# A change to a kernel

A Trainium2 kernel in raw Bass. Each change is traced through the code before it is run; then its result is given, and at the end why.

## The inputs

From the reference program:

~~~python
D_MODEL = 1024
BATCH = 1
SEQ = 512
DEPTH = 1
CHUNK = 64
Q_BLOCK = 128
EPS = 1e-6
DIFF_HEADS = 8
DIFF_DH = 64
DIFF_W = DIFF_HEADS * 2 * DIFF_DH
CH_HEADS = 8
CH_DH = 64
CH_W = CH_HEADS * CH_DH
CH_LEFT = 8
REL_CLIP = 128
PEER_HEADS = 8
PEER_NKEYS = 128
PEER_NEXP = PEER_NKEYS * PEER_NKEYS
PEER_DKEY = 128
PEER_TOPK = 16
PEER_BLOCK = 128
IN_SIZES = (DIFF_W, DIFF_W, DIFF_W, CH_W, CH_W, CH_W, D_MODEL, D_MODEL)
IN_COLS = sum(IN_SIZES)
IN_SPLITS = tuple(int(s) for s in np.cumsum(IN_SIZES)[:-1])
DEPTH_2 = 2
N_META = 16
N_MIXERS = 3
LEAD_PAD = (-N_META) % CHUNK
RMS_EPS = 1e-6
D_FF = 4 * D_MODEL
GDN_QK_HEADS = 8
GDN_V_HEADS = 16
GDN_HEAD_DIM = 128
GDN_CONV = 4
GDN_QK_DIM = GDN_QK_HEADS * GDN_HEAD_DIM
GDN_V_DIM = GDN_V_HEADS * GDN_HEAD_DIM
GDN_CONV_DIM = 2 * GDN_QK_DIM + GDN_V_DIM
GDN_IN = GDN_CONV_DIM + GDN_V_DIM + 2 * GDN_V_HEADS
MLSTM_HEADS = 8
MLSTM_QK_DIM = D_MODEL // 2
MLSTM_V_DIM = D_MODEL
MLSTM_DQK = MLSTM_QK_DIM // MLSTM_HEADS
def setup_inputs(seed=0):
    out = dict(first_inputs(seed))
    for name, value in second_inputs(seed + 1).items():
        if name != "x":
            out[name + "_2"] = value
    return out
def setup_inputs(seed=0):
    import zlib
    import numpy as np
    out = dict(_drawn_inputs(seed))
    spreads = {}
    factors = {'b_gate': 8.0,
     'diff_lk1': 2.774,
     'diff_lq2': 2.903,
     'diff_subln_w': 4.244,
     'chunk_rel_bias': 6.502,
     'norm2_w': 8.0,
     'peer_u': 2.943,
     'gdn_norm_2': 4.399,
     'mlstm_norm_2': 27.931,
     'ffn_norm_2': 3.299}
    for name, (base, spread) in spreads.items():
        noise = np.random.default_rng([zlib.crc32(name.encode()), seed]).standard_normal(out[name].shape)
        drawn = base * np.exp(spread * noise) if base else spread * noise
        out[name] = jnp.asarray(drawn.astype(out[name].dtype))
    for name, factor in factors.items():
        out[name] = (out[name] * factor).astype(out[name].dtype)
    return out
~~~

## The kernel

This version passes the check below. Parts that the changes do not touch are left out, as marked.

~~~python
from contextlib import ExitStack
import itertools
import math
import numpy as np
import concourse.bass as bass
from concourse import mybir
ALU = mybir.AluOpType
ACT = mybir.ActivationFunctionType
F32 = mybir.dt.float32
F32R = mybir.dt.float32r
U32 = mybir.dt.uint32
AX = mybir.AxisListType.X
# ... lines 13 to 15 left out
AHEAD = 24
HELD = 6
ONEHOT = 3.1
NROW = 128
A0, NT = 16 + NROW, 512 - NROW
ROWS_EARLY = 32
# ... lines 22 to 55 left out
        self.engine, self.ins, self.by = engine, ins, by
    def then_inc(self, name, *key):
        s = self.engine.signals
        if self.ins is None:
            s.count(name, key, self.by, self.engine.name)
        else:
            self.ins.then_inc(s.sem(name), self.by)
class Engine:
# ... lines 64 to 66 left out
    def wait_ge(self, name, *key):
        if self.q is None:
            return
        v = self.signals.value[name, key]
        sem = SHARED.get(name, name)
        if v > self.seen.get(sem, 0):
            self.q.wait_ge(self.signals.sem(sem), v)
            self.seen[sem] = v
    def mm(self, out, l, r, start=True, stop=True):
        return Issued(self, self.q and self.q.matmul(out, l, r, start=start, stop=stop), 1)
# ... lines 77 to 95 left out
    def copy(self, out, in_):
        return self.act(out, in_, ACT.Copy)
# ... lines 98 to 110 left out
    def tcopy(self, out, in_):
        return Issued(self, self.q and self.q.tensor_copy(out, in_), 1)
    def reduce(self, out, in_, op):
        return Issued(self, self.q and self.q.tensor_reduce(out=out, in_=in_, op=op, axis=AX), 1)
    def max8(self, out, in_):
        return Issued(self, self.q and self.q.max(out, in_), 1)
    def max_index(self, out, vals, in_):
        return Issued(self, self.q and self.q.max_index(out, vals, in_), 1)
    def match_replace(self, out, vals, in_):
        return Issued(self, self.q and self.q.match_replace(
            out=out, in_to_replace=vals, in_values=in_, imm_value=-3.0e38), 1)
# ... lines 122 to 139 left out
        self.bufs, self.at, self.slot, self.before = bufs, {}, {}, {}
# ... lines 141 to 144 left out
    def take(self, key, below=99):
        assert self.can(below), ("no buffer has been given back", key)
        assert key not in self.at, key
        n = next(n for n, (j, _) in enumerate(self.free) if j < below)
        j, given = self.free.pop(n)
        self.at[key], self.slot[key], self.before[key] = self.bufs[j], j, given
        if self.last is not None:
            self.before[key] = self.last.get(self.bufs[j], ())
        return self.bufs[j]
    def place(self, key, buf, *given):
        self.at[key], self.before[key] = buf, given
    def give(self, key, *given):
        if key not in self.slot:
            return
        j = self.slot[key]
        self.free.append((j, given))
        if self.last is not None:
            self.last[self.bufs[j]] = given
def clear(engine, ring, key):
    for signal in ring.before[key]:
        engine.wait_ge(*signal)
    return ring.at[key]
def weave(main, side):
    for k in side:
        for _ in range(k):
            next(main, None)
    for _ in main:
        pass
def merge(*streams):
    live = [[0, i, steps, n] for i, (steps, n) in enumerate(streams)]
    while live:
        live.sort(key=lambda s: (s[0] / s[3], s[1]))
        for s in live:
            k = next(s[2], None)
            if k is None:
                live.remove(s)
                break
            if k:
                s[0] += k
                break
        else:
            raise AssertionError("every stream waits")
def expert_pairs():
    return [(g, g + 1) for i in range((32 - AHEAD) // 2) for g in (AHEAD + 2 * i, 6 * i, 6 * i + 2, 6 * i + 4)]
def plan():
# ... lines 190 to 205 left out
    pairs = expert_pairs()
# ... lines 207 to 253 left out
        self.ring, self.weights, self.x, self.width, self.needs = ring, weights, x, width, needs
# ... lines 255 to 258 left out
def build(nc, X, out, scratch, scratch2, scratch3):
    ctx = ExitStack()
    with ctx:
# ... lines 262 to 264 left out
        ctx.enter_context(nc.sbuf_tensor("slab", [128, NCOL + 16], F32))
        PS = [ctx.enter_context(nc.psum_tensor(f"bank{i}", [128, 512], F32))[:, :] for i in range(8)]
        top = [0]
        n_alloc = [0]
        def alloc(name, *dims, dt=F32):
            n = int(np.prod(dims))
            o = top[0]
            top[0] += n
            assert top[0] <= NCOL, (name, top[0], NCOL)
            n_alloc[0] += 1
            a = nc.alloc_sbuf_tensor_at(f"{name}_{n_alloc[0]}", [128, n], dt, offset=base_at + 4 * o,
                                        align_bytes=4)[:, :]
            if len(dims) == 2:
                return a.rearrange("p (a b) -> p a b", a=dims[0])
            if len(dims) == 3:
                return a.rearrange("p (a b c) -> p a b c", a=dims[0], b=dims[1])
            return a
# ... lines 282 to 284 left out
        def do(kind, *args):
            ORDER.append((kind, args))
# ... lines 287 to 337 left out
        def slab(name, i):
            if not ready:
                send()
                prepare()
            n = ready.pop(0)
            assert (SLABS[n].name, SLABS[n].i) == (name, i), (SLABS[n].name, SLABS[n].i, name, i)
            return n
        def done_with(n, g):
            WS.give(n, ("dense", g))
            prepare()
        GROUPS = []
        def group(ring, weights, x, width, needs=None, pieces=None):
            g = len(GROUPS)
            ring.take(("g", g))
            GROUPS.append(Group(ring, weights, x, width, needs or (lambda k: ()), pieces or [len(weights)]))
            return g
        def dense(g):
            n = len(GROUPS[g].weights)
            for k in range(n):
                do("dense", g, k)
                if k < n - 1:
                    yield 1
        def dense_together(gs):
            for k in range(8):
                for g in gs:
                    do("dense", g, k)
# ... lines 364 to 366 left out
        def given_back(g, *signal):
            GROUPS[g].ring.give(("g", g), signal)
        def by_slab(n, o=0):
            return [(n, o + k) for k in range(8 - o)]
# ... lines 371 to 391 left out
        PD = banks(0, 1, 2)
        PA = banks(3, 4, 5, 6, 7)
        def of_x(a, b):
            return lambda k: (XH[:, k, a:b], XL[:, k, a:b])
# ... lines 396 to 478 left out
        TILES = [(u, i) for u in range(12) for i in range(4)]
        def of(h, l, a=0, b=512):
# ... lines 481 to 530 left out
        def weigh(u, i):
# ... lines 532 to 543 left out
        def values(u, i):
# ... lines 545 to 568 left out
        def attend(first, last):
            for j in range(first, last):
                done, rest = (TILES[x] if 0 <= x < 48 else None for x in (j - 2, j - 1))
# ... lines 572 to 622 left out
        top[0] = att_base
# ... lines 624 to 661 left out
        top[0] = base
        AF = Ring([alloc("af", NT) for _ in range(4)])
        xn2 = normed("norm2", [(16, 528)])
        tt_at = top[0]
        TT_ = alloc("tt", 3, NT)
        IDX, GT, HID, GA = (alloc(n, 128) for n in ("idx", "gt", "hid", "ga"))
        NEUR = {}
        def neurons_ahead(first, last):
            for j in range(first, last):
                s = slab("u", j)
                g = NEUR[j] = group(PD, by_slab(s), of_x(A0, 528), NT)
                yield from dense(g)
                done_with(s, g)
                AF.take(j)
                do("spill", j)
                given_back(g, "gelu", j)
                AF.give(j, (f"spill{AF.slot[j]}", j))
                yield 1
        FS_FIRST = alloc("fs", 4, NT)
        GB_AT = top[0]
        GBR = Ring([alloc("gb", 128, 32) for _ in range(2)])
        QP_AT = top[0]
        QP = alloc("qp", 8, 512)
# ... lines 685 to 708 stand in the diff
        ABF = alloc("abf", 2, 128)
        TK = alloc("tk", 3, 128)
        RS = alloc("rs", 16)
        iota = CS["iota"]
        select_done = (("tt", 3),)
        g_done = (("g_out0", NT // 32 - 2), ("g_out1", NT // 32 - 1))
        stage_end = top[0]
        top[0] = QP_AT
# ... lines 717 to 722 stand in the diff
        ends = top[0]
        top[0] = S_AT
        ROWS_A = Ring([alloc("row", 1024) for _ in range(4)], given=select_done + (("dot", ROWS_EARLY - 1),))
        assert top[0] <= ends
        top[0] = ends
# ... lines 728 to 731 left out
        top[0] = max(top[0], stage_end)
        XT = alloc("xt", 1024)
        top[0] = GB_AT
        ROWS_E = Ring([alloc("row", 1024) for _ in range(4)])
        top[0] = GB_AT
        AA_BUFS += [alloc2("aa", 4, NT) for _ in range(2)]
        FS = Ring([FS_FIRST, alloc("fs", 4, NT)])
        row_bufs += [alloc("row", 1024) for _ in range(4)]
        assert top[0] <= S_AT
        for top[0] in (sq_at, rt_at, tt_at):
# ... lines 742 to 745 left out
        for n in range(128 + ROWS_EARLY):
# ... lines 747 to 752 left out
        def rows(first, last):
            ring, _ = row_of(first)
            ahead = len(ring.bufs) - 1
# ... lines 756 to 781 left out
        def select():
            def scores_of(tl, s):
                for hh in range(2):
                    PA.take(("ks", tl, s, hh))
                    do("key_scores", tl, s, hh)
                    PA.give(("ks", tl, s, hh), ("ss", tl, s, hh))
            def weights_out(tl):
                PA.take(("tk", tl))
                do("weights_out", tl)
                PA.give(("tk", tl), ("tt", tl))
            def x_rows(half):
                PA.take(("xt", half))
                do("x_rows", half)
                PA.give(("xt", half), ("xt", half))
            early = rows(0, ROWS_EARLY)
            def some_early(tl, n):
                for _ in range(n if tl else 0):
                    if next(early, None):
# ... lines 800 to 810 stand in the diff
                        scores_of(tl + 1, s)
                    yield from some_early(tl, 2)
                if tl > 1:
                    weights_out(tl - 1)
                do("pairs", tl)
                do("top16", tl, 2)
                yield 20
                yield from some_early(tl, 2)
                do("picked", tl)
# ... lines 820 to 826 stand in the diff
                    for half in range(2):
                        x_rows(half)
                    next(early)
                    continue
                do("weights", tl)
                yield 3
            yield from some_early(3, ROWS_EARLY)
            yield 2
            weights_out(3)
            yield 3
            more = rows(ROWS_EARLY, ROWS_FIRST)
            next(more)
            for tb in range(NT // 32):
                G_MEM["gb"].take(tb)
                for q8 in range(4):
# ... lines 842 to 847 left out
                    if q8 % 2:
                        next(more, None)
                    yield ONEHOT
                    G_MEM["o1"].give((tb, q8), ("ohmm", tb, q8, 1))
                    G_MEM["o2"].give((tb, q8), ("ohmm", tb, q8, 1))
# ... lines 853 to 860 stand in the diff
            if g < AHEAD:
                FS.take(g)
                do("fetch", g)
        def weighted(g):
# ... lines 865 to 874 left out
        def neurons(g, js):
            if 0 in js:
                AA.take(g)
            for j in js:
                s = slab("u", g * 4 + j)
                d = NEUR[g * 4 + j] = group(PD, by_slab(s), of_x(A0, 528), NT)
# ... lines 881 to 890 left out
        pairs = expert_pairs()
        order = [g for pair in pairs for g in pair]
        def back(m, side, lo):
            a, b = pairs[m]
            g = pairs[m][side]
            for q in (lo // 2, lo // 2 + 1):
                s = slab("v", 4 * g + q)
                for db in (2 * q, 2 * q + 1):
                    ws = [(s, 4 * (db % 2) + j) for j in range(4)]
# ... lines 900 to 921 left out
        more = rows(ROWS_FIRST, 256)
# ... lines 923 to 979 left out
        top[0] = base
# ... lines 981 to 987 left out
        def ffn(layer):
# ... lines 989 to 999 left out
            for half in range(2):
                for fbs in [(0, 1, 2)] + [(fb,) for fb in range(3, 16)]:
                    ss = [slab(f"up{layer}", 16 * half + fb) for fb in fbs]
# ... lines 1003 to 1015 left out
                for fb in range(8):
                    ws = [slab(f"down{layer}", 4 * fb + 2 * half + q) for q in range(2)]
# ... lines 1018 to 1035 left out
        def last_outputs(layer, names, xs, signal, ring, third=iter(())):
            ws = [slab(*n) for n in names]
# ... lines 1038 to 1093 left out
        QS = Ring([QK[:, i, :, :] for i in (1, 3)])
        KS = Ring([QK[:, i, :, :] for i in (0, 2, 4)])
# ... lines 1096 to 1114 left out
        top[0] = work
# ... lines 1116 to 1120 left out
        top[0] = bb_at
# ... lines 1122 to 1124 left out
        top[0] = gdn_end
# ... lines 1126 to 1163 left out
        def dense_gdn(t):
# ... lines 1165 to 1231 left out
            if 0 <= p < 7:
                while p not in out_ready:
                    yield 0
                ws = [slab("gdn_out", 2 * p + e) for e in range(2)]
# ... lines 1236 to 1405 left out
        top[0] = base
# ... lines 1407 to 1424 left out
        top[0] = work
# ... lines 1426 to 1429 left out
        top[0] = work
        last_h = alloc("ogh", 2, 528, dt=F32R)
        top[0] = work + 2 * 1152
        last_l = alloc("ogl", 2, 528, dt=F32R)
        OX1.place(3, (last_h, last_l), ("mo", 2, 8))
        top[0] = ml_end
# ... lines 1436 to 1464 left out
        def dense_ml(t):
            for p, ns in ((t, (0, 1, 2, 3)), (t - 1, (4, 5))):
# ... lines 1467 to 1476 left out
                if p == 0 and ns[0] == 0:
                    ss = [slab("w_ml", n) for n in range(3)]
# ... lines 1479 to 1499 left out
            if 0 <= p < 3:
                while p not in out1_ready:
                    yield 0
                ws = [slab("ml_out", 2 * p + e) for e in range(2)]
# ... lines 1504 to 1655 left out
        def pe_program(pe):
# ... lines 1657 to 1663 left out
            def dense(g, k):
                G = GROUPS[g]
                if k == 0:
                    clear(pe, G.ring, ("g", g))
                out = PS[G.ring.at["g", g]][:, 0:G.width]
                n, ko = G.weights[k]
                s, (hi, lo) = SLABS[n], WS.at[n]
                pe.wait_ge("w_lo_" + s.lo, n, ko // s.parts * s.parts)
                for signal in G.needs(k):
                    pe.wait_ge(*signal)
                xh, xl = G.x(k)
                last = k == len(G.weights) - 1
                pe.mm(out, hi[:, ko, :], xh, k == 0, False)
                pe.mm(out, hi[:, ko, :], xl, False, False)
                i = pe.mm(out, lo[:, ko, :], xh, False, last)
                if last:
                    i.then_inc("dense", g)
                if k == G.half:
                    i.then_inc("dense", g, "half")
            def rms_sum(key):
                ring, parts, n, _, _ = RMS[key]
                ps = PS[clear(pe, ring, key)][:, 0:n]
                for i in range(len(parts)):
                    pe.wait_ge("sq", *key, i)
                    pe.mm(ps, ONES, SQ.at[("sq",) + key + (i,)][:, 0:n], i == 0, i == len(parts) - 1).then_inc(
                        "ssum", *key, i)
            def rms_total(key):
                ps = PS[clear(pe, PA, key)][:, 0:RMS[key][2]]
                pe.wait_ge("sq", *key, 0)
                pe.mm(ps, ONES, RT.at[key][:, 0:RMS[key][2]]).then_inc("ssum", *key, 0)
            def rms_part(key, i, need):
# ... lines 1695 to 1697 left out
                pe.mm(ps, ONES, SQ.at[("sq",) + key + (i,)][:, 0:n], i == 0, i == len(parts) - 1).then_inc(
# ... lines 1699 to 1705 left out
            def scores(u, i):
                N = 128 * (i + 1)
                pe.wait_ge("qkv", u, 1)
                for m in range(2):
                    ps = PS[clear(pe, PA, ("sc", u, i, m))]
                    pe.mm(ps[:, 0:N], QT.at[u][m * 64:m * 64 + 64, i * 128:(i + 1) * 128],
# ... lines 1712 to 1718 left out
            def values(u, i, m):
# ... lines 1720 to 1722 left out
                for n in range(i + 1):
                    at = AT.at[u, i, m][:, n * 128:(n + 1) * 128]
                    if u < 8:
                        x = pe.mm(po[:, i * 128:(i + 1) * 128], VT.at[u][:, n, :], at, n == 0, n == i)
                    else:
# ... lines 1728 to 1733 stand in the diff
                pe.wait_ge("keys", 0)
                for h in range(4):
                    i = pe.mm(ps[:, h * 128:(h + 1) * 128],
                              QP[s * 64:s * 64 + 64, 4 * hh + h, tl * 128:(tl + 1) * 128],
                              KEY[s * 64:s * 64 + 64, 4 * hh + h, :])
                i.then_inc("ks", tl, s, hh)
            def x_rows(half):
                ps = PS[clear(pe, PA, ("xt", half))]
                for n in range(4):
# ... lines 1743 to 1745 left out
                    pe.mm(o, XH[:, k, 16:A0].bitcast(F32), IDENT, True, False)
                    i = pe.mm(o, XL[:, k, 16:A0].bitcast(F32), IDENT, False, True)
                i.then_inc("xt_mm", half)
            def row_sums(half):
                ps = PS[clear(pe, PA, ("row_sums", half))]
# ... lines 1751 to 1755 left out
            def weights_out(tl):
# ... lines 1757 to 1788 left out
            def pair(p, g):
# ... lines 1790 to 1792 left out
                first, second = sorted((2 * KS.slot[p], 2 * QS.slot[p] + 1))
# ... lines 1794 to 1902 left out
            def ml_state(p, c):
# ... lines 1904 to 1907 left out
                pe.mm(ps[:, 0:128], KE1.at[p][:, c, :], BV1.at[p][:, c, :])
                pe.mm(ps[:, 128:256], KE1.at[p][:, c, :], ONES).then_inc("msn", p, c)
            def ml_scan(p, c):
# ... lines 1911 to 1918 left out
                for x, o in ((bv, 0), (ONES, 128)):
                    i = pe.mm(ps[:, o:o + 128], x, dd, True, c == 0)
                    if c:
                        i = pe.mm(ps[:, o:o + 128], ST1.at[p, c][:, o:o + 128], ec, False, True)
# ... lines 1923 to 1929 stand in the diff
                ml_dup=ml_dup, ml_decay=ml_decay, ml_pairs=ml_pairs, ml_state=ml_state, ml_scan=ml_scan))
        def dv_program(dv):
            def fence(i):
                dv.drain().then_inc("fence_dv", i)
# ... lines 1934 to 1961 left out
            def resid(g, fb, a, b):
                ps = PS[GROUPS[g].ring.at["g", g]][:, 0:b - a]
                dv.wait_ge("dense", g)
                dv.tt(H[:, fb, a:b], H[:, fb, a:b], ps, ALU.add).then_inc("resid", g)
            def lam():
# ... lines 1967 to 1970 left out
                dv.reduce(LAM[:, 0:2], LP, ALU.add).then_inc("lam", 2)
# ... lines 1972 to 1974 left out
                dv.ts(LAM[:, 5:6], LAM[:, 4:5], LAM0, -1.0, ALU.add, ALU.mult).then_inc("lam", 4)
                dv.ts(SUB, col("subln"), 1.0 - LAM0, None, ALU.mult).then_inc("lam", 5)
            def scores(u, i):
                N = 128 * (i + 1)
                for m in range(2):
# ... lines 1980 to 1982 left out
                    if u < 8:
                        dv.wait_ge("nd", 0)
                        dv.stt(s, ND[:, 512 - N:512], 2.0 ** (-(u + 1)) * 8.0, ps, ALU.mult, ALU.add).then_inc(
                            "biased", u, i, m)
                    else:
                        dv.wait_ge("bias", u)
                        dv.stt(s, ps, 0.125, BIASR.at[u][:, m, 512 - N:512], ALU.mult, ALU.add).then_inc(
# ... lines 1990 to 1998 left out
            def weigh(u, i):
# ... lines 2000 to 2004 left out
                if u < 8:
# ... lines 2006 to 2011 left out
                    dv.stt(s1, s1, c1[:, 3:4], s2, ALU.mult, ALU.add).then_inc("prob", u, i, 0)
                    return
                for m, (s, c) in enumerate(((s1, c1), (s2, c2))):
                    dv.wait_ge("srec", u, i, m)
                    dv.ts(s, s, c[:, 3:4], None, ALU.mult).then_inc("prob", u, i, m)
            def att_split(u):
# ... lines 2018 to 2024 left out
            def gated(fb, n):
                g = BR[fb, 2 + n]
                dv.wait_ge("dense", g)
                dv.wait_ge("gate", fb, n)
                dv.tt(G1.at[fb, n], G1.at[fb, n], PS[PD.at["g", g]], ALU.mult).then_inc("gated", fb, n)
            def merge(fb):
                t = G1.at[fb, 0]
                dv.wait_ge("gated", fb, 1)
# ... lines 2033 to 2047 stand in the diff
                for h, (src, v, i) in enumerate(jobs):
                    dv.wait_ge("top_a", tl, w, h)
                    dv.max_index(i[:, 0:8].bitcast(U32), v[:, 0:8], src).then_inc("top_b", tl, w, h)
                for h, (src, v, i) in enumerate(jobs):
                    dv.match_replace(S2[h][:, 0:n], v[:, 0:8], src).then_inc("top_c", tl, w, h)
                for h, (src, v, i) in enumerate(jobs):
                    dv.wait_ge("top_c", tl, w, h)
                    dv.max8(v[:, 8:16], S2[h][:, 0:n]).then_inc("top_d", tl, w, h)
                for h, (src, v, i) in enumerate(jobs):
                    dv.wait_ge("top_d", tl, w, h)
                    dv.max_index(i[:, 8:16].bitcast(U32), v[:, 8:16], S2[h][:, 0:n]).then_inc("top", tl, w, h)
            def fixed():
                ps = PS[PA.at["fixed",]]
                return ps[:, 0:128], ps[:, 128:384].rearrange("p (s h k) -> p s h k", s=2, h=8)
# ... lines 2062 to 2071 stand in the diff
                dv.ts(AB[:, 0, :].bitcast(U32), ci, 4, None, ALU.logical_shift_right).then_inc("ab", tl, 0)
                dv.ts(AB[:, 1, :].bitcast(U32), ci, 15, None, ALU.bitwise_and).then_inc("ab", tl, 1)
                dv.wait_ge("ab", tl, 1)
                dv.tcopy(ABF, AB.bitcast(U32)).then_inc("abf", tl)
            def pick(tl, s):
                dv.wait_ge("abf", tl)
                dv.wait_ge("if_f", tl)
                if s or tl:
                    dv.wait_ge("picked", *((tl, 0) if s else (tl - 1, 1)))
                dv.wait_ge("fixed")
                dv.tt(EQ, ABF[:, s, :].unsqueeze(2).to_broadcast([128, 128, 16]),
                      fixed()[0][:, 0:16].unsqueeze(1).to_broadcast([128, 128, 16]), ALU.is_equal).then_inc("eq", tl, s, 0)
                e4 = EQ.rearrange("p (h k) a -> p h k a", h=8)
                dv.wait_ge("eq", tl, s, 0)
                dv.tt(e4, e4, fixed()[1][:, s, :, :].unsqueeze(2).to_broadcast([128, 8, 16, 16]), ALU.mult).then_inc(
# ... lines 2087 to 2090 left out
                dv.reduce(TK[:, s, :], EQ, ALU.add).then_inc("picked", tl, s)
            def soft_weights(tl):
                g3 = TK[:, 2, :].rearrange("p (h k) -> p h k", h=8)
                mx = RS[:, 8:16]
                dv.tcopy(mx, CV[:, :, 0:1].rearrange("p a b -> p (a b)")).then_inc("gmax", tl)
                dv.wait_ge("gmax", tl)
                dv.tt(CV, CV, mx.unsqueeze(2).to_broadcast([128, 8, 16]), ALU.subtract).then_inc("gsub", tl)
                dv.wait_ge("gexp", tl)
                dv.reduce(RS[:, 0:8], g3, ALU.add).then_inc("gsum", tl, 0)
# ... lines 2100 to 2102 left out
                dv.wait_ge("picked", tl, 1)
                out = TK[:, 2, :] if tl else GT
                dv.tt(out.rearrange("p (h k) -> p h k", h=8), g3,
                      RS[:, 0:8].unsqueeze(2).to_broadcast([128, 8, 16]), ALU.mult).then_inc("gw", tl)
            def weights(tl):
                soft_weights(tl)
            def listed():
                soft_weights(0)
                dv.stt(TK[:, 0, :], TK[:, 0, :], 128.0, TK[:, 1, :], ALU.mult, ALU.add).then_inc("list", 0)
                dv.wait_ge("list", 0)
                dv.tcopy(IDX.bitcast(U32), TK[:, 0, :]).then_inc("list", 1)
# ... lines 2114 to 2123 left out
            def row_sum(n, k):
# ... lines 2125 to 2128 left out
                if k:
                    dv.wait_ge("rsum", k - 1)
                    dv.stt(ACC, row, GA[:, k:k + 1], ACC, ALU.mult, ALU.add).then_inc("rsum", k)
# ... lines 2132 to 2134 left out
            def row_sums(half):
                dv.wait_ge("row_tr", half)
                h = H[:, 4 * half:4 * half + 4, 16:A0]
                dv.tt(h, h, PS[PA.at["row_sums", half]].rearrange("p (k t) -> p k t", k=4), ALU.add).then_inc(
# ... lines 2139 to 2316 left out
            def ml_logf():
# ... lines 2318 to 2320 left out
                dv.tt(lf, lf, tmp, ALU.add).then_inc("mlp", 6)
# ... lines 2322 to 2326 left out
            def ml_decay(p, g):
# ... lines 2328 to 2330 left out
                dv.tt(three(dd, g), ps3(PS[PA.at["mdec", p, g]]),
                      CC1[:, 3 * g:3 * g + 3, p:p + 1].to_broadcast([128, 3, 128]), ALU.subtract).then_inc(
                    "mdd", p, g, 0)
            def ml_pairs(p, g):
# ... lines 2335 to 2340 left out
                dv.tt(three(ke, g), ps3(PS[PA.at["mkt", p, g]]),
                      LC1[:, 3 * g:3 * g + 3, p:p + 1].to_broadcast([128, 3, 128]), ALU.mult).then_inc("mke", p, g)
            def ml_state(p, c):
# ... lines 2344 to 2346 left out
                if c == 0:
                    dv.tcopy(st, ps).then_inc("mst", p, 0)
                    return
                dv.wait_ge("mst", p, c - 1)
                dv.stt(st, ST1.at[p, c], LB1[:, c, p:p + 1], ps, ALU.mult, ALU.add).then_inc("mst", p, c)
# ... lines 2352 to 2366 left out
            def ml_split(p, e, hf):
                oh, ol = OX1.at[p]
                a, b = (16, 528) if hf is None else LATE[hf]
                key = (p, e) if hf is None else (p, e, hf)
                dv.wait_ge("mogh", *key)
                dv.tt(ol[:, e, a:b], ZM.at[p][:, e, 48 + a:48 + b], oh[:, e, a:b].bitcast(F32), ALU.subtract).then_inc(
# ... lines 2373 to 2379 stand in the diff
                gdn_exp=gdn_exp, conv=conv, l2=l2, decay=decay, pair=pair, keys_out=keys_out,
                level0=level0, level_x=level_x, level_t=level_t, scan_r=scan_r, scan_s=scan_s, gdn_gate=gdn_gate,
                gdn_split=gdn_split, gw_split=gw_split, gw_bias=gw_bias, ml_if=ml_if, ml_softplus=ml_softplus, ml_logf=ml_logf,
                ml_decay=ml_decay, ml_pairs=ml_pairs, ml_state=ml_state, ml_div=ml_div, ml_gate=ml_gate,
                ml_split=ml_split))
        def ac_program(ac):
# ... lines 2386 to 2395 left out
            def split(n):
# ... lines 2397 to 2400 left out
                for k in range(0, 8, s.parts):
                    ac.copy(hi[:, k:k + s.parts, :], raw[:, k:k + s.parts, :]).then_inc("w_hi", n, k)
# ... lines 2403 to 2430 left out
            def norm(key, k):
# ... lines 2432 to 2435 left out
                ac.copy(XH[:, k, a:b], ring.at[("q",) + key + (k,)][:, 0:b - a]).then_inc("xh", *key, k)
# ... lines 2437 to 2445 left out
            def att_copy(u, kind):
                g = ATT_G[u, kind]
                b = clear(ac, (QT, KT, VF)[kind], u)
                ac.wait_ge("dense", g)
                ac.copy(b, PS[PD.at["g", g]]).then_inc("qkv", u, kind)
            def att_vt(u):
                b = clear(ac, VT, u)
                ac.wait_ge("vt", u)
                ac.copy(b, PS[PA.at["vt", u]].rearrange("p (a b) -> p a b", a=4)).then_inc("v", u)
# ... lines 2455 to 2461 left out
            def transp(u, i, m):
# ... lines 2463 to 2465 left out
                ac.copy(a[:, 0:N], PS[PA.at["tp", u, i, m]][:, 0:N]).then_inc("pT", u, i, m)
            def att_out(u):
                o = clear(ac, OO, u)
                ac.wait_ge("val", u, 3, 0 if u < 8 else 1)
                ac.copy(o, PS[PA.at["po", u]]).then_inc("oo", u)
            def att_split(u):
                if u < 8:
                    ac.wait_ge("on", u)
                    ac.copy(ODH[:, u, :], OO.at[u]).then_inc("oh", u)
                else:
                    ac.wait_ge("oo", u)
                    ac.copy(OCH[:, u - 8, :], OO.at[u]).then_inc("oh", u)
            def gate(fb, n):
                g = BR[fb, n]
                t = clear(ac, G1, (fb, n))
                ac.wait_ge("dense", g)
                ac.act(t, PS[PD.at["g", g]], ACT.Sigmoid, bias=col("bgate", 8 * n + fb)).then_inc("gate", fb, n)
            def merge(fb):
                ac.wait_ge("merged", fb)
                ac.copy(MGH[:, fb, :], G1.at[fb, 0]).then_inc("mh", fb)
            def keys():
                ac.dma(KEY, X["keys"].rearrange("p (k t) -> p k t", k=8)).then_inc("keys", 0)
            def query(h):
                g = WQ[h]
                ac.wait_ge("dense", g)
                ac.copy(QP[:, h, :], PS[PD.at["g", g]]).then_inc("query", h)
            def spill(j):
                g = NEUR[j]
                f = clear(ac, AF, j)
                ac.wait_ge("dense", g)
                ac.act(f, PS[PD.at["g", g]][:, 0:NT], ACT.Gelu).then_inc("gelu", j)
                ac.wait_ge("gelu", j)
                ac.dma(scratch2[j], f).then_inc(f"spill{AF.slot[j]}", j)
# ... lines 2499 to 2510 stand in the diff
                ac.act(TK[:, 2, :].rearrange("p (h k) -> p h k", h=8), CV, ACT.Exp).then_inc("gexp", 0)
            def x_rows(half):
                ac.wait_ge("xt_mm", half)
                ac.copy(XT[:, 512 * half:512 * half + 512], PS[PA.at["xt", half]]).then_inc("xt", half)
            def row_gelu(b):
# ... lines 2516 to 2518 left out
            def weights(tl):
# ... lines 2520 to 2524 left out
            def weights_out(tl):
                ac.wait_ge("tk", tl)
                ac.copy(TT_[:, :, tl * 128 - NROW:(tl + 1) * 128 - NROW],
# ... lines 2528 to 2535 left out
            def g_out(tb):
                ac.wait_ge("gb", tb, 3, 1)
                ac.dma(scratch[:, :, tb, :].rearrange("g p x -> p g x"),
                       G_MEM["gb"].at[tb].rearrange("p (g j) t -> p g (j t)", g=32)).then_inc(f"g_out{tb % 2}", tb)
            def high(f, g, j):
                ah, _ = clear(ac, AA, g)
                ac.wait_ge("aw", g, j)
                ac.copy(ah[:, j, :], f).then_inc("ah", g, j)
            def gelu(g, j):
                d = NEUR[g * 4 + j]
                f = clear(ac, AF, (g, j))
                ac.wait_ge("dense", d)
                ac.act(f, PS[PD.at["g", d]][:, 0:NT], ACT.Gelu).then_inc("gelu", g * 4 + j)
# ... lines 2549 to 2551 left out
            def relu2(layer, half, fb, a, b, g):
                f = clear(ac, FTR[layer], (half, fb, a))[:, 0:b - a]
                ac.wait_ge("dense", g)
                ac.act(f, PS[PD.at["g", g]][:, 0:b - a], ACT.Relu).then_inc("relu", g)
                if half:
                    ac.wait_ge("dense", LAST_DOWN[layer, 0])
                ac.wait_ge("rsq", g)
                ac.copy(FFH[layer][:, fb, a:b], f).then_inc("fh", g)
# ... lines 2560 to 2571 left out
            def ba_split():
                ac.wait_ge("ba_w", 0)
                ac.copy(BAH, BAW).then_inc("bah", 0)
# ... lines 2575 to 2639 left out
            def gdn_split(p, e, hf):
# ... lines 2641 to 2644 left out
                ac.copy(oh[:, e, a:b], ZG.at[p][:, e, 48 + a:48 + b]).then_inc("ogh", *key)
            def scan_s(p, c):
                ac.wait_ge("so", p, c)
                ac.copy(flat_pair(VD.at[p])[:, c, :], PS[PA.at["so", p, c]][:, 0:128]).then_inc("o", p, c)
# ... lines 2649 to 2653 left out
            def gw_split():
                ac.wait_ge("if_w", 0)
                ac.copy(GWH, GWT).then_inc("gwh", 0)
# ... lines 2657 to 2673 left out
            def ml_take(p, n, hf):
# ... lines 2675 to 2678 left out
                if n >= 4:
                    z = clear(ac, ZM, p)
                    ac.wait_ge("dense", g)
# ... lines 2682 to 2684 left out
                ac.wait_ge("dense", g)
# ... lines 2686 to 2698 left out
            def ml_pairs(p, g):
# ... lines 2700 to 2703 left out
                ac.copy(three(bv, g), ps3(PS[PA.at["mvt", p, g]])).then_inc("mbv", p, g)
            def ml_scan(p, c):
# ... lines 2706 to 2708 left out
                ac.copy(flat_pair(VD1.at[p])[:, c, :], ps[:, 0:128]).then_inc("mn", p, c)
                ac.act(den[:, c, :], ps[:, 128:256], ACT.Abs).then_inc("mden", p, c)
            def ml_split(p, e, hf):
                oh, _ = clear(ac, OX1, p)
                a, b = (16, 528) if hf is None else LATE[hf]
                key = (p, e) if hf is None else (p, e, hf)
                ac.wait_ge("mog", p, 2 if hf is None else 1 + hf, 1)
                ac.copy(oh[:, e, a:b], ZM.at[p][:, e, 48 + a:48 + b]).then_inc("mogh", *key)
# ... lines 2717 to 2723 stand in the diff
                scan_v=scan_v, scan_s=scan_s, gdn_split=gdn_split,
                ml_load=ml_load, gw_split=gw_split, ml_if=ml_if, ml_softplus=ml_softplus, ml_dup=ml_dup, ml_exp=ml_exp,
                ml_take=ml_take, ml_decay=ml_decay, ml_pairs=ml_pairs, ml_scan=ml_scan, ml_split=ml_split))
        def po_program(po):
# ... lines 2728 to 2752 left out
            def row(n):
# ... lines 2754 to 2757 left out
                po.gather(buf, IDX[:, k:k + 1].bitcast(U32), X[kind + "_rows"]).then_inc(f"row{ring.slot[key]}", n)
            def g_written(f):
                for n in range(2):
                    po.wait_ge(f"g_out{n}", 6 + n)
                for n in range(4):
                    po.wait_ge(f"spill{n}", 4 * AHEAD - 4 + n)
# ... lines 2764 to 2782 left out
            def gdn_dup(n):
                if n == 2:
                    po.wait_ge("cum", 0)
                    po.tt(RR[0], CUM[:, :, 63:64].to_broadcast([16, 9, 64]), CUM, ALU.subtract).then_inc("rr", 0)
                    po.wait_ge("rr", 0)
                if n == 3:
                    po.tcopy(RR[2], CUM[:, :, 63:64].to_broadcast([16, 9, 64])).then_inc("rr", 1)
# ... lines 2790 to 2894 left out
        for name, write in programs.items():
# ... lines 2896 to 2905 left out
    I = {k: np.asarray(v) for k, v in inputs.items()}
# ... lines 2907 to 2971 left out
~~~

## The check

Each version is built for the chip and then run in the instruction-level simulator with its race detector on. The run must end, and the outputs must be finite and agree with the reference within bounds. A version can fail by a data race, a semaphore race, a deadlock, NaN or inf, wrong values, a read of memory that it has not written, or a refusal by the build. The simulator fills memory that was never written with NaN and refuses most reads of bytes that still belong to an earlier tile.

## Change 1, to the kernel above

~~~diff
--- before.py
+++ after.py
@@ -685,24 +685,14 @@
         S_AT = top[0]
         KEY = alloc("key", 8, 128)
         do("keys")
-        WQ = {}
-        for hs in ((0, 1, 2), (3,), (4,), (5,), (6,), (7,)):
-            ss = [slab("w_q", h) for h in hs]
-            for h, s in zip(hs, ss):
-                WQ[h] = group(PD, by_slab(s), of_x(16, 528), 512, lambda k: xn2(16, k))
-            dense_together([WQ[h] for h in hs])
-            for h, s in zip(hs, ss):
-                done_with(s, WQ[h])
-                do("query", h)
-                given_back(WQ[h], "query", h)
-        SS = alloc("ss", 16, 128)
+        SS = alloc("ss", 2, 16, 128)
+        CA = SS[:, 1].rearrange("p (h x) k -> p h (x k)", h=8)
         S2_AT = top[0]
         S2 = [alloc("s2", 256) for _ in range(8)]
         top[0] = S2_AT
         EQ = alloc("eq", 128, 16)
-        VV = alloc("vv", 2, 8, 16)
-        II = alloc("ii", 2, 8, 16)
-        CA = alloc("ca", 8, 256)
+        VV = [alloc("vv", 2, 8, 16) for _ in range(2)]
+        II = [alloc("ii", 2, 8, 16) for _ in range(2)]
         CV = alloc("cv", 8, 16)
         CI = alloc("ci", 8, 16)
         AB = alloc("ab", 2, 128)
@@ -717,6 +707,40 @@
         G_MEM = dict(o1=Ring([alloc("oh1", 8, 128) for _ in range(2)], given=select_done),
                      o2=Ring([alloc("oh2", 8, 128) for _ in range(2)], given=select_done), gb=GBR)
         assert top[0] <= S_AT
+        WQ = {}
+        def query_begin(h):
+            s = slab("w_q", h)
+            WQ[h] = group(PD, by_slab(s), of_x(16, 528), 512, lambda k: xn2(16, k))
+            return s
+        def query_end(h):
+            do("query", h)
+            given_back(WQ[h], "query", h)
+        def first_scores(h):
+            for s in range(2):
+                PA.take(("ks", "first", h, s))
+            do("first_scores", h)
+            for s in range(2):
+                PA.give(("ks", "first", h, s), ("ss", h, s))
+        ws = [query_begin(h) for h in range(3)]
+        dense_together([WQ[h] for h in range(3)])
+        done_with(ws[0], WQ[0])
+        for h in range(3):
+            query_end(h)
+        for h in (1, 2):
+            done_with(ws[h], WQ[h])
+        first_scores(0)
+        do("first_top", 0)
+        for h in range(3, 8):
+            s = query_begin(h)
+            for k, _ in enumerate(dense(WQ[h])):
+                if h == 3 and k in (2, 4):
+                    first_scores(k // 2)
+                    do("first_top", k // 2)
+            done_with(s, WQ[h])
+            query_end(h)
+            if h > 3:
+                first_scores(h - 1)
+                do("first_top", h - 1)
         top[0] = S_AT
         GJ = Ring([alloc("gj", NT // 32, 4, 32) for _ in range(2)])
         AA_BUFS = [alloc2("aa", 4, NT)]
@@ -800,11 +824,8 @@
                         yield 1.25
             PA.take(("fixed",))
             do("fixed")
-            for s in range(2):
-                scores_of(0, s)
-                yield 1
             for tl in range(4):
-                for s in range(2):
+                for s in range(2 if tl > 1 else 0):
                     do("top16", tl, s)
                     yield 11.5
                     if tl < 3:
@@ -820,7 +841,9 @@
                 for s in range(2):
                     do("pick", tl, s)
                     yield 7
-                    yield from some_early(tl, 2)
+                    yield from some_early(tl, 2 if tl > 1 else 3)
+                    if tl == 0:
+                        scores_of(2, s)
                 if tl == 0:
                     do("listed")
                     yield 3
@@ -853,8 +876,13 @@
                 do("g_out", tb)
                 G_MEM["gb"].give(tb, (f"g_out{tb % 2}", tb))
             PA.give(("fixed",), ("oh2", NT // 32 - 1, 3, 7))
-        merge((neurons_ahead(0, 4 * AHEAD - HELD), 9 * (4 * AHEAD - HELD)),
-              (select(), 4 * 60 + 1.25 * ROWS_EARLY + 5 + NT // 8 * ONEHOT))
+        ahead = neurons_ahead(0, 4 * AHEAD - HELD)
+        for _ in range(3):
+            next(ahead)
+        first_scores(7)
+        do("first_top", 7)
+        merge((ahead, 9 * (4 * AHEAD - HELD)),
+              (select(), 4 * 60 - 46 + 1.25 * ROWS_EARLY + 5 + NT // 8 * ONEHOT))
         def load(g):
             GJ.take(g)
             do("g_load", g)
@@ -1728,6 +1756,16 @@
                         x = pe.mm(po[m * 64:m * 64 + 64, i * 128:(i + 1) * 128],
                                   VT.at[u][:, n, m * 64:m * 64 + 64], at, n == 0, n == i)
                 x.then_inc("val", u, i, m)
+            def first_scores(h):
+                ps = [PS[clear(pe, PA, ("ks", "first", h, s))] for s in range(2)]
+                pe.wait_ge("query", h)
+                pe.wait_ge("keys", 0)
+                for n in range(4):
+                    tl, s = n // 2, n % 2
+                    i = pe.mm(ps[s][:, tl * 128:(tl + 1) * 128],
+                              QP[s * 64:s * 64 + 64, h, tl * 128:(tl + 1) * 128], KEY[s * 64:s * 64 + 64, h, :])
+                    if tl:
+                        i.then_inc("ks", "first", h, s)
             def key_scores(tl, s, hh):
                 ps = PS[clear(pe, PA, ("ks", tl, s, hh))]
                 pe.wait_ge("query", 7)
@@ -1923,7 +1961,7 @@
                 i.then_inc("mo", p, c)
             program(pe, dict(
                 fence=fence, constants=constants, dense=dense, rms_sum=rms_sum, rms_total=rms_total, rms_part=rms_part, att_vt=att_vt, scores=scores, transp=transp,
-                values=values, key_scores=key_scores, weights_out=weights_out, x_rows=x_rows, row_sums=row_sums,
+                values=values, key_scores=key_scores, first_scores=first_scores, weights_out=weights_out, x_rows=x_rows, row_sums=row_sums,
                 onehot=onehot, ba=ba,
                 gdn_dup=gdn_dup, pair=pair, keys_out=keys_out,
                 level_x=level_x, level_t=level_t, scan_r=scan_r, scan_v=scan_v, scan_s=scan_s, ml_if=ml_if,
@@ -2033,15 +2071,32 @@
                 dv.tt(t, t, G1.at[fb, 1], ALU.add).then_inc("merged", fb)
                 dv.wait_ge("mh", fb)
                 dv.tt(MGL[:, fb, :], t, MGH[:, fb, :].bitcast(F32), ALU.subtract).then_inc("ml", fb)
+            def first_top(h):
+                dv.wait_ge("ss", h, 1)
+                jobs = [(n // 2, n % 2, SS[:, n // 2, n % 2 * 8 + h, :], S2[4 * (h % 2) + n][:, 0:128],
+                         VV[n // 2][:, n % 2, h, :], II[n // 2][:, n % 2, h, :].bitcast(U32)) for n in range(4)]
+                for tl, w, src, rest, v, i in jobs:
+                    dv.max8(v[:, 0:8], src).then_inc("top_a", tl, w, h)
+                for tl, w, src, rest, v, i in jobs:
+                    dv.wait_ge("top_a", tl, w, h)
+                    dv.max_index(i[:, 0:8], v[:, 0:8], src).then_inc("top_b", tl, w, h)
+                for tl, w, src, rest, v, i in jobs:
+                    dv.match_replace(rest, v[:, 0:8], src).then_inc("top_c", tl, w, h)
+                for tl, w, src, rest, v, i in jobs:
+                    dv.wait_ge("top_c", tl, w, h)
+                    dv.max8(v[:, 8:16], rest).then_inc("top_d", tl, w, h)
+                for tl, w, src, rest, v, i in jobs:
+                    dv.wait_ge("top_d", tl, w, h)
+                    dv.max_index(i[:, 8:16], v[:, 8:16], rest).then_inc("top", tl, w, h)
             def top16(tl, w):
                 if w < 2:
                     dv.wait_ge("ss", tl, w, 1)
-                    jobs = [(SS[:, w * 8 + h, :], VV[:, w, h, :], II[:, w, h, :]) for h in range(8)]
+                    jobs = [(SS[:, 0, w * 8 + h, :], VV[tl % 2][:, w, h, :], II[tl % 2][:, w, h, :]) for h in range(8)]
                 else:
                     dv.wait_ge("cand", tl)
                     jobs = [(CA[:, h, :], CV[:, h, :], CI[:, h, :]) for h in range(8)]
                 n = 128 if w < 2 else 256
-                if tl and w == 0:
+                if tl and w == (0 if tl > 1 else 2):
                     dv.wait_ge("picked", tl - 1, 1)
                 for h, (src, v, i) in enumerate(jobs):
                     dv.max8(v[:, 0:8], src).then_inc("top_a", tl, w, h)
@@ -2062,10 +2117,11 @@
             def pairs(tl):
                 dv.wait_ge("top", tl, 1, 7)
                 clear(dv, PA, ("fixed",))
-                dv.tcopy(fixed()[1], II.bitcast(U32)).then_inc("if_f", tl)
+                dv.wait_ge("fixed")
+                dv.tcopy(fixed()[1], II[tl % 2].bitcast(U32)).then_inc("if_f", tl)
                 dv.tt(CA.rearrange("p h (a b) -> p h a b", a=16),
-                      VV[:, 0, :, :].unsqueeze(3).to_broadcast([128, 8, 16, 16]),
-                      VV[:, 1, :, :].unsqueeze(2).to_broadcast([128, 8, 16, 16]), ALU.add).then_inc("cand", tl)
+                      VV[tl % 2][:, 0, :, :].unsqueeze(3).to_broadcast([128, 8, 16, 16]),
+                      VV[tl % 2][:, 1, :, :].unsqueeze(2).to_broadcast([128, 8, 16, 16]), ALU.add).then_inc("cand", tl)
             def picked(tl):
                 ci = CI.rearrange("p a b -> p (a b)").bitcast(U32)
                 dv.wait_ge("top", tl, 2, 7)
@@ -2373,7 +2429,7 @@
                     "mogl", *key)
             program(dv, dict(
                 fence=fence, constants=constants, split=split, norm=norm, resid=resid, lam=lam, scores=scores,
-                weigh=weigh, att_split=att_split, gated=gated, merge=merge, top16=top16, pairs=pairs, picked=picked,
+                weigh=weigh, att_split=att_split, gated=gated, merge=merge, top16=top16, first_top=first_top, pairs=pairs, picked=picked,
                 pick=pick, weights=weights, low=low, listed=listed, row_dot=row_dot, row_weight=row_weight,
                 row_sum=row_sum, row_sums=row_sums, onehot=onehot, gelu=gelu, weighted=weighted,
                 relu2=relu2, ba_split=ba_split, gdn_softplus=gdn_softplus, gdn_decay=gdn_decay,
@@ -2499,12 +2555,16 @@
             def fixed():
                 ps = PS[clear(ac, PA, ("fixed",))]
                 ac.copy(ps[:, 0:128], iota).then_inc("fixed")
+            def first_scores(h):
+                for s in range(2):
+                    ac.wait_ge("ks", "first", h, s)
+                    ac.copy(SS[:, :, s * 8 + h, :],
+                            PS[PA.at["ks", "first", h, s]][:, 0:256].rearrange("p (t k) -> p t k", t=2)).then_inc("ss", h, s)
             def key_scores(tl, s, hh):
                 a0 = s * 8 + hh * 4
-                if tl:
-                    ac.wait_ge("top", tl - 1, s, 7)
+                ac.wait_ge("top", 0 if tl == 2 else 2, s, 7)
                 ac.wait_ge("ks", tl, s, hh)
-                ac.copy(SS[:, a0:a0 + 4, :], PS[PA.at["ks", tl, s, hh]].rearrange("p (a b) -> p a b", a=4)).then_inc(
+                ac.copy(SS[:, 0, a0:a0 + 4, :], PS[PA.at["ks", tl, s, hh]].rearrange("p (a b) -> p a b", a=4)).then_inc(
                     "ss", tl, s, hh)
             def listed():
                 ac.wait_ge("gsub", 0)
@@ -2717,7 +2777,7 @@
             program(ac, dict(
                 fence=fence, constants=constants, split=split, rms_sum=rms_sum, rms_squares=rms_squares, rms_part=rms_part, rms_inv=rms_inv, norm=norm, x_load=x_load, meta_in=meta_in, lam=lam, att_copy=att_copy,
                 att_vt=att_vt, exps=exps, transp=transp, att_out=att_out, att_split=att_split, gate=gate,
-                merge=merge, keys=keys, query=query, spill=spill, fixed=fixed, key_scores=key_scores, weights=weights, weights_out=weights_out, listed=listed, x_rows=x_rows, row_gelu=row_gelu, g_out=g_out,
+                merge=merge, keys=keys, query=query, spill=spill, fixed=fixed, key_scores=key_scores, first_scores=first_scores, weights=weights, weights_out=weights_out, listed=listed, x_rows=x_rows, row_gelu=row_gelu, g_out=g_out,
                 onehot=onehot, gelu=gelu, weighted=weighted, relu2=relu2,
                 gdn_load=gdn_load, ba_load=ba_load, gw_load=gw_load, ba_split=ba_split, ba=ba, gdn_softplus=gdn_softplus, gdn_dup=gdn_dup,
                 gdn_exp=gdn_exp, gdn_take=gdn_take, conv_v=conv_v, conv_qk=conv_qk, decay=decay, rows_out=rows_out,
~~~

### Trace

1. Hunks in order.
 - Allocation: the query loop moves down. `SS` becomes `[128,2,16,128]`, `CA` becomes a view of `SS[:, 1]`, `VV` and `II` become pairs.
 - After `G_MEM`: new query loop, `first_scores`, `first_top`, using PA banks, `ks`, `ss`, `top*`.
 - `select`: the two `scores_of(0, s)` go; `top16(tl, s)` for s<2 runs only for tl 2 and 3; `scores_of(2, s)` follows `pick(0, s)`; the argument of `some_early` after `pick` becomes 3 for tl 0 and 1.
 - Merge: three steps of `neurons_ahead` come first, then head 7; one weight changes.
 - PE: `first_scores`. DVE: `first_top`, plus indices and waits in `top16` and `pairs`. ACT: `first_scores`, and a new wait in `key_scores`. Three program dicts gain names.

2. Space. Old stage: SS 2048, VV 256, II 256, CA 2048. New: SS 4096, VV 512, II 512, no CA. Growth is 512 words, 2 KiB per partition, moving `stage_end` up, and `XT` by at most that. `NCOL` and the base are left out, so the total cannot be formed. `o1` and `o2` take 4 × 1024 = 4096 words from `QP_AT`, exactly QP's 8 × 512, so `assert top[0] <= S_AT` holds as before. GJ, AA and ROWS_A still begin at `S_AT`, with unchanged sizes.

3. Shape of `CA`. `SS[:, 1]` is `[128,16,128]`; `"p (h x) k -> p h (x k)"` with h=8 gives x=2 and contiguous rows of 256. `top16` uses `CA[:, h, :]` with n = 256, which matches.

4. Heads covered? The first three queries run together, then `first_scores(0)`. Inside h=3 `dense` yields for k 0..6: k=2 gives head 1, k=4 gives head 2. h=4..7 give heads 3..6. Head 7 follows three steps of `ahead`. Each head 0..7 comes once, each after its `query_end` was issued. Slabs are requested as w_q 0..7 then u 0, the old order, so the assert in `slab` sees the same sequence. PD has three banks: heads 0..2 fill it, and all are returned before h=3 takes one.

5. PE `first_scores(h)`. Banks are cleared for s=0 and 1, then `query` h and `keys` are awaited. n=0: bank s0 cols 0–127; n=1: bank s1 cols 0–127; n=2: s0 cols 128–255 with inc `ks,first,h,0`; n=3: s1 with inc `ks,first,h,1`. Could two row tiles hit one bank? s=0 uses partitions 0–63 and s=1 uses 64–127, each with its own bank, so no. ACT reads bank s0 while n=3 writes s1: different banks. Does the n=2 increment cover n=0? The Trainium skill's tensor-engine page says matmuls complete in program order, so yes. Each matmul starts its own group and nothing accumulates across them, so clearing the bank's bits does no harm.

6. Bank reuse. `PA.give(("ks","first",h,s), ("ss",h,s))` makes the next taker wait for `ss` under key (h,s), which ACT increments as `"ss", h, s`. The older keys have three parts (tl,s,hh), so no name collides. At most two banks are held at once before `fixed` is taken; the ring has five.

7. ACT copy: output `SS[:, :, s*8+h, :]` is `[128,2,128]` and input is 256 columns viewed as (t k). Column block tl goes to SS[tl], head s*8+h. The old layout was a0 = s*8+hh*4, the same row numbering.

8. `first_top(h)` waits for `ss` (h,1), which follows (h,0) on ACT. Four jobs use S2 slots 4*(h%2)+n: heads 0, 2, … use 0..3, odd heads 4..7. RAW chains: every max8 is covered by the `top_a` waits before `match_replace` reads v; `top_c` precedes max8 on `rest`; `top_d` precedes the final max_index. Slot reuse at h+2 is a write after a read on one engine, with head h+1's chain of waits between. Operands are F32 rows of 128 with eight values, and the indices are bitcast U32, as in `top16`.

9. `CA` over tile 1's scores: can `pairs(0)` overwrite them too early? Tile 1's last readers of `SS[:, 1]` are the max8, max_index and match_replace of head 7. `pairs(0)` waits for `top` (0,1,7), the second of the last four; before it DVE waited for `top_c` up to (1,1,7). The remaining max_index for tile 1 reads `rest`, not SS. ACT never writes `SS[:, 1]` afterwards, since `key_scores` writes `SS[:, 0, ...]`. The suspicion falls.

10. ACT rewriting `SS[:, 0]`. Only tl=2 and 3 reach `key_scores`. For tl=2 it waits for `top` (0,s,7), after every read of tile 0's half s. For tl=3 it waits for `top` (2,s,7), emitted just earlier by `top16(2, s)`. DVE's `top16(2,0)` waits for `ss` (2,0,1), whose work was queued after `pick(0,0)`. No engine waits on something queued behind its own wait.

11. EQ aliases S2. `top16(1,2)` now has the `picked` (0,1) wait, because tl=1 reaches S2 first at w=2: `w == (0 if tl > 1 else 2)`. For tl 2 and 3 it is at w=0. For tl=0 the earlier S2 users are `first_top`'s, on DVE, and `picked(0)` waits for `top` (0,2,7) before EQ is written. Closed by that condition.

12. VV and II. Tile 2 reuses index 0 after `pairs(0)` read it on the same engine; tile 1 keeps index 1 from `first_top` until `pairs(1)`, which waits for `top` (1,1,7), the very last. `if_f` and `cand` read `[tl % 2]`, the same index that was written.

13. `fixed` bank. DVE writes columns 128–383 while ACT writes 0–127 of that bank. With `scores_of(0, s)` gone, `ss` no longer orders the two, and the PSUM page calls such an overlap a collision. The added `dv.wait_ge("fixed")` before `tcopy` closes it; `fixed` is incremented by ACT's copy.

14. Correction to step 2's scope: the stage's memory is now written earlier, after query 0 instead of query 7. Its previous tenants must be finished; query 0 depends on `xn2` and so on the residual after attention, and KEY and QP were already written there. No printed reader of the old tenants runs later. ROWS_A and o1/o2 still wait for `tt` 3, which follows all picks.

15. Early rows: the changed step counts only shift where the gathers, `row_dot` and `row_gelu` are queued. At tl=0 `some_early` still runs zero times, so nothing gathers before `listed` writes IDX; `some_early(3, ROWS_EARLY)` drains the rest.

16. Weighing: each removed wait has a replacement, and every new access has an ordered writer. The riskiest access is `CA` laid over `SS[:, 1]`, closed by the `top_c` waits in `first_top` and `dv.wait_ge("top", tl, 1, 7)` in `pairs`. The open point is the 2 KiB growth against the unseen `NCOL`. The forecast is a pass.

Verdict before the run: it passes the check (chance of passing: 83 in 100).

### Result

The version passed the check. It also gave the right result on a Trainium2 chip.

## Why change 1 passed

A near version failed with a data race:

~~~text
PsumBankConflict: PSUM bank conflict (core 0): PE WRITE(bank3) and the earlier PE WRITE(bank3) both use PSUM bank 3, partitions 0-31, and nothing orders them: the earlier instruction is PE instruction #2289 and engine PE is only synchronized with PE instructions through #2282. PSUM collision: two Tensor Engine matmuls from different row tiles (stationary operands at SBUF partitions 0 and 64, tiling mode 64x128) write the same PSUM bank quadrant (partitions 0-127 and 0-127) without ordering. The PE array runs different row tiles of one tiling mode concurrently; on trn2 this is NRT error 1004 (PSUM_COLLISION) at 4 or more fp32 columns per matmul and silently wrong sums at 1-2 columns.
[cut]
~~~

From that version to this one (the hunks that bear on the fault; 2 others are left out):

~~~diff
--- before.py
+++ after.py
@@ -717,7 +717,9 @@
             given_back(WQ[h], "query", h)
         def first_scores(h):
-            PA.take(("ks", h))
+            for s in range(2):
+                PA.take(("ks", "first", h, s))
             do("first_scores", h)
-            PA.give(("ks", h), ("ss", h))
+            for s in range(2):
+                PA.give(("ks", "first", h, s), ("ss", h, s))
         ws = [query_begin(h) for h in range(3)]
         dense_together([WQ[h] for h in range(3)])
@@ -1756,12 +1758,13 @@
                 x.then_inc("val", u, i, m)
             def first_scores(h):
-                ps = PS[clear(pe, PA, ("ks", h))]
+                ps = [PS[clear(pe, PA, ("ks", "first", h, s))] for s in range(2)]
                 pe.wait_ge("query", h)
                 pe.wait_ge("keys", 0)
                 for n in range(4):
                     tl, s = n // 2, n % 2
-                    i = pe.mm(ps[:, n * 128:(n + 1) * 128],
+                    i = pe.mm(ps[s][:, tl * 128:(tl + 1) * 128],
                               QP[s * 64:s * 64 + 64, h, tl * 128:(tl + 1) * 128], KEY[s * 64:s * 64 + 64, h, :])
-                i.then_inc("ks", h)
+                    if tl:
+                        i.then_inc("ks", "first", h, s)
             def key_scores(tl, s, hh):
                 ps = PS[clear(pe, PA, ("ks", tl, s, hh))]
@@ -2553,7 +2557,8 @@
                 ac.copy(ps[:, 0:128], iota).then_inc("fixed")
             def first_scores(h):
-                ac.wait_ge("ks", h)
-                ac.copy(SS[:, :, h:16:8, :], PS[PA.at["ks", h]].rearrange("p (t s k) -> p t s k", t=2, s=2)).then_inc(
-                    "ss", h)
+                for s in range(2):
+                    ac.wait_ge("ks", "first", h, s)
+                    ac.copy(SS[:, :, s * 8 + h, :],
+                            PS[PA.at["ks", "first", h, s]][:, 0:256].rearrange("p (t k) -> p t k", t=2)).then_inc("ss", h, s)
             def key_scores(tl, s, hh):
                 a0 = s * 8 + hh * 4
~~~

The easiest place to break is PE `first_scores`. Its four matmuls alternate their stationary operand between `QP` partitions 0–63 (`s` = 0) and 64–127 (`s` = 1), so neighbours are different row tiles. The Trainium skill's PSUM page says such tiles may not write one bank × quadrant together and that software must keep them apart. Program order on PE is not enough here.

The line that keeps it right is `ps = [PS[clear(pe, PA, ("ks", "first", h, s))] for s in range(2)]`, with one `PA.take` and one `PA.give` per `s`. Each bank then receives only one row tile per head, and its next taker waits for ACT's `ss` of that head and half.

The near version took a single bank, `PS[clear(pe, PA, ("ks", h))]`, and wrote all four blocks `ps[:, n * 128:(n + 1) * 128]` into it. The message reports just that: two PE writes to bank 3, which is in `PA`, with stationary operands at partitions 0 and 64 and nothing ordering them. It does not print the kernel function, but the hunks that bear on the fault change only `first_scores`, where the near version put both row tiles in one bank, and with them the version passed. In the kernel before the change, `key_scores` took its own bank per `(tl, s, hh)`.

A second risk, DVE and ACT in the `fixed` bank, is closed by `dv.wait_ge("fixed")`.

The trace in hindsight. The forecast was right. Step 5 decided it: it asked whether two row tiles could hit one bank and closed the question with the separate banks; step 13 closed the `fixed` bank.

One step is false. Step 14 says "after query 0 instead of query 7". ACT gets `query` 0, 1 and 2 before `first_scores(0)`, so the first `SS` write follows query 2.

The 2 KiB growth, 4096 words for `o1` and `o2`, head order and index pairs recount correctly. The result settles the doubt of step 2: the growth fits `NCOL`. Step 2 is loose on one point: AA is allocated after GJ, so only the run of the two begins at `S_AT`. Step 14's view of earlier tenants and its `tt` order rested partly on left-out lines.

To carry over. When matmuls whose stationary operands start at different partitions are gathered into one function, check that no two row tiles of one tiling mode write the same PSUM bank and quadrant without ordering, even in disjoint columns.
